# A change to a kernel

A Trainium2 kernel in raw Bass. Each change is traced through the code before it is run; then its result is given, and at the end why.

## The inputs

From the reference program:

~~~python
D_MODEL = 2048
BATCH = 1
SEQ = 256
DEPTH = 1
DEC_BATCH = 8
DEC_SEQ = 1
PAST_LEN = 2048
PAGE_SIZE = 128
POOL_WINDOWS = (2, 4, 8, 16)
POOL_GROUPS = 4
POOL_DIM = D_MODEL
POOL_GC = POOL_DIM // POOL_GROUPS
POOL_BUF = 15
D_INNER = 2 * D_MODEL
SSD_HEAD_DIM = 64
SSD_HEADS = D_INNER // SSD_HEAD_DIM
SSD_GROUPS = 8
SSD_HPG = SSD_HEADS // SSD_GROUPS
D_STATE = 128
CONV_WIDTH = 4
CONV_DIM = D_INNER + 2 * SSD_GROUPS * D_STATE
SSD_CHUNK = 128
N_MEM = 256
MEM_HEADS = 4
MEM_HEAD_DIM = 128
MEM_DIM = MEM_HEADS * MEM_HEAD_DIM
D_FF = -(-8 * D_MODEL // (3 * 256)) * 256
IN_DIM = POOL_DIM + D_INNER + CONV_DIM + SSD_HEADS + 2 * D_MODEL
SPLIT_1 = POOL_DIM
SPLIT_2 = SPLIT_1 + D_INNER
SPLIT_3 = SPLIT_2 + CONV_DIM
SPLIT_4 = SPLIT_3 + SSD_HEADS
SPLIT_5 = SPLIT_4 + D_MODEL
ALPHA = (2 * DEPTH) ** 0.25
BETA = (8 * DEPTH) ** -0.25
LN_EPS = 1e-5
RMS_EPS = 1e-5
kernel_name = 'hybrid_pool_ssd_memory_decoder_step'
~~~

The reference program's inputs, by name, type and shape:

~~~text
x_prompt: float32 [1, 256, 2048]
x_sample: float32 [8, 1, 2048]
mem_prompt: float32 [1, 256, 2048]
state_ssd: float32 [1, 8, 64, 64, 128]
state_conv: float32 [1, 8, 3, 6144]
state_pool: float32 [1, 8, 15, 2048]
cache_mem_k: float32 [1, 8, 256, 4, 128]
cache_mem_v: float32 [1, 8, 256, 4, 128]
w_in: float32 [1, 2048, 16448]
w_pool: float32 [1, 4, 512, 512]
pool_scale: float32 [1, 2048]
w_pool_br: float32 [1, 2048, 2048]
conv_w: float32 [1, 4, 6144]
conv_b: float32 [1, 6144]
dt_bias: float32 [1, 64]
a_log: float32 [1, 64]
d_skip: float32 [1, 64]
ssd_norm_w: float32 [1, 4096]
w_ssd_br: float32 [1, 4096, 2048]
w_out: float32 [1, 2048, 2048]
ln_mix_g: float32 [1, 2048]
ln_mix_b: float32 [1, 2048]
w_mq: float32 [1, 2048, 512]
w_mk: float32 [1, 2048, 512]
w_mv: float32 [1, 2048, 512]
w_mo: float32 [1, 512, 2048]
ln_mem_g: float32 [1, 2048]
ln_mem_b: float32 [1, 2048]
w_ffn_gate: float32 [1, 2048, 5632]
w_ffn_up: float32 [1, 2048, 5632]
w_ffn_down: float32 [1, 5632, 2048]
ln_ffn_g: float32 [1, 2048]
ln_ffn_b: float32 [1, 2048]
~~~

## The kernel

This version passes the check below. Parts that the changes do not touch are left out, as marked.

~~~python
from contextlib import ExitStack, contextmanager
import math
import numpy as np
import concourse.bass as bass
from concourse import mybir
F32 = mybir.dt.float32
F32R = mybir.dt.float32r
ALU = mybir.AluOpType
ACT = mybir.ActivationFunctionType
AX_X = mybir.AxisListType.X
P = 128
D_MODEL = 2048
SEQ = 256
NSAMP = 8
T = SEQ + NSAMP
KT = D_MODEL // P
WINDOWS = (2, 4, 8, 16)
POOL_HIST = 15
GROUPS = 8
HPG = 8
HEADS = 64
D_INNER = 4096
# ... lines 23 to 25 left out
CT = CONV_DIM // P
CPG = CT // GROUPS
XPG = 4
YT = D_INNER // P
N_MEM = 256
MH = 4
MHD = 128
# ... lines 33 to 38 left out
RING = 4
# ... lines 40 to 44 left out
VEC_AT, _at = {}, 0
for _name, _n in VECS:
    VEC_AT[_name] = _at
    _at += _n
NVEC = _at
# ... lines 50 to 57 left out
U_Q = 2 * 4
U_MO = 8
U_F1 = (FT // 2) * 8
# ... lines 61 to 67 stand in the diff
class Tally:
    def __init__(self):
        self.base, self.k, self.per, self.reg = 0, 0, 0, None
    def add(self, n=1):
        self.k += n
        return self.now()
    def now(self, less=0):
        v = self.base + self.k - less
        return v if self.reg is None else self.reg * self.per + v
# ... lines 77 to 81 left out
def rounds(eng, n, tallies, per):
    with eng.Fori(0, n) as i:
        frozen = {}
        for name, p in per.items():
            t = tallies[name]
            t.base, t.k, t.per, t.reg = t.base + t.k, 0, p, i
        for name, t in tallies.items():
            if name not in per:
                frozen[name] = t.k
        yield i
        for name, p in per.items():
            assert tallies[name].k == p, (name, tallies[name].k, p)
        for name, t in tallies.items():
            assert name in per or t.k == frozen.get(name, 0), (name, t.k)
    for name, p in per.items():
        t = tallies[name]
        t.base, t.k, t.reg = t.base + n * p, 0, None
# ... lines 99 to 106 left out
def plan_pooling():
# ... lines 108 to 113 left out
    events, block, unit, item = [], 0, 0, 0
    for kind, i in order:
        e = Event(kind, i, block, unit, item)
        block, unit, item = block + len(e.blocks), e.end, item + e.tiles
# ... lines 118 to 127 left out
def flat(ap):
    return ap.rearrange("p a b -> p (a b)")
def build(nc, a, o):
    ctx = ExitStack()
    with ctx:
        def sem(name):
            return ctx.enter_context(nc.semaphore(name))
# ... lines 135 to 149 left out
        resid = alloc(ctx, "resid", [P, KT, T])
        ident = alloc(ctx, "ident", [P, P])
        ones = alloc(ctx, "ones", [P, P])
        vec = alloc(ctx, "vec", [P, NVEC])
        rc = alloc(ctx, "rc", [P, 4, 16])
        phs = alloc(ctx, "phs", [P, KT, NSAMP])
        eps = alloc(ctx, "eps", [P, 2])
        total = alloc(ctx, "total", [P, T])
        dtxc = alloc(ctx, "dtxc", [P, GROUPS * NSAMP, XPG])
        decc = alloc(ctx, "decc", [P, GROUPS * NSAMP, XPG])
# ... lines 160 to 164 left out
        M = [ctx.enter_context(nc.psum_tensor(f"M{j}", [P, 512], F32)) for j in range(4)]
# ... lines 166 to 169 left out
        yH, yL = overlay(0, yH=([P, YT, T], F32R), yL=([P, YT, T], F32R))
        (zs, cumbc, xdt, BT, CTt, cbm, cmask, E, MM, Btok, bcs, R, cacc, dttok, ncum, wtok, dts, chist) = overlay(
# ... lines 172 to 175 left out
            wtok=([P, 2, HEADS],), dts=([P, YT, 2 * NSAMP],), chist=([P, CT, NSAMP],))
        SG = GROUPS * NSAMP
        KEEP = YB + (2 * KT * T + 4 * T + KT * 23 + 2 * T) * 4
        xsamp, zsamp, bcp, tails = overlay(
            KEEP, xsamp=([P, SG, XPG],), zsamp=([P, SG, XPG],), bcp=([P, SG],), tails=([P, CT, 11],))
        CS, prod = overlay(KEEP + (2 * XPG + 1) * SG * 4, CS=([P, SG, XPG],), prod=([P, XPG, P],))
        sqs = flat(prod[:, 0:2, :]).rearrange("p (s i) -> p s i", i=XPG)
        srstd = prod[:, 2, 0:SG]
        rstd = E[:, 0, 0:SEQ]
        xs = resid[:, 0:XPG, :]
        yg = resid[:, XPG:2 * XPG, :]
        wdt, hist, hpool, S, dAtok, pcol, pxs, ctmp = overlay(
            0, wdt=([P, KT, HEADS],), hist=([P, CT, NSAMP * 3],), hpool=([P, KT, NSAMP, POOL_HIST],),
            S=([HEADS, 8, T],), dAtok=([P, 2, HEADS],), pcol=([HEADS, 4],), pxs=([HEADS, 2 * NSAMP],),
            ctmp=([P, CT, NSAMP],))
        mixH, mixL, tmp, utail, sgA = overlay(
            YB, mixH=([P, KT, T], F32R), mixL=([P, KT, T], F32R), tmp=([P, 4, T],), utail=([P, KT, 23],),
            sgA=([P, 2, T],))
        UT = POOL_HIST + T
        V = flat(resid[:, :, :])[:, XPG * T:XPG * T + 4 * UT].rearrange("p (l j t) -> p l j t", l=2, j=2)
        U_AT = XPG * T + 4 * UT
        U = flat(resid[:, :, :])[:, U_AT:U_AT + 4 * UT].rearrange("p (r j t) -> p r j t", r=2, j=2)
        FST_AT = U_AT + 4 * UT
        fst = flat(resid[:, :, :])[:, FST_AT:FST_AT + XPG * P]
# ... lines 200 to 207 stand in the diff
            memraw=([P, 2, 4 * N_MEM],), PT=([P, 2, 512],), ssT=([P, 2, 32],),
            sP=([32, N_MEM],), sPT=([P, 2, 32],), smx=([P, 9],), snm=([P, 9],), srs=([P, 9],), sri=([P, 9],))
        kc, qT = overlay(YB, kc=([P, MH, NSAMP, N_MEM],), qT=([P, MH, T],))
# ... lines 211 to 221 left out
        scr_bc = nc.dram_tensor("scr_bc", (GROUPS * NSAMP, P), F32, kind="Internal").ap()
        scr_cc = nc.dram_tensor("scr_cc", (GROUPS * NSAMP, P), F32, kind="Internal").ap()
        landed = [sem(f"landed{k}") for k in range(RING)]
        hi_ready, lo_ready, used = sem("hi_ready"), sem("lo_ready"), sem("used")
# ... lines 226 to 232 stand in the diff
            "y3_ready yh_ready yl_ready cum_in bc_out st_in0 st_in1 st_out0 st_out1 fst_out "
            "uraw pool_f mix_hi mix_lo wp_ready sgm br_read res_ready "
            "ln_sum mean_ready cen_ready sqc_ready sqc_used  lsd_ready xn_ready "
            "mem_in0 mem_in1 mem_hi mem_lo kt_ready vn_ready kc_in0 kc_in1 vc_in0 vc_in1 sum_ready smx_ready q_ready sc_ps mx_ready p_ready pn_ready "
            "pt_ps pt_ready o_ps o_hi o_lo ss_ps ss_sb sst_ps sp_exp sp_n spt_ps spt_sb so_ps "
            "h_read h_hi h_lo outs").split()}
# ... lines 239 to 256 left out
        def _(pe):
# ... lines 258 to 266 left out
            def unit(plan):
                u = t["unit"]
                assert u.base % RING == 0 and (u.reg is None or u.per % RING == 0)
                slot = u.k % RING
# ... lines 271 to 345 left out
            def rms():
                pe.wait_ge(s["sq_sum"], t["sq"].add())
                pe.matmul(M[0][:, 0:SEQ], ones[:, :], zs[:, 0, 0:SEQ], start=True, stop=True).then_inc(s["rms_ps"], 1)
# ... lines 349 to 364 left out
            bc_units(SETS[0], before=lambda q: pe.wait_ge(s["x_lo"], q // 4 + 2))
# ... lines 366 to 368 left out
            with rounds(pe, GROUPS - 1, t, dict(unit=U_BCX + U_Z, raw=6, xbc=6, xdt=2, m=8, btok=1, xw=1, sq=1,
                                                z=4, fst=1, sd=1)):
# ... lines 371 to 376 stand in the diff
                    if k >= 4:
                        kind, count = READ[k - 4]
# ... lines 379 to 382 left out
                if e.kind == "in":
                    if e.i < 2:
# ... lines 385 to 390 stand in the diff
                    if e.i == 0:
                        state()
# ... lines 393 to 399 left out
            def branch(H, L, kts, between=None, ready=None):
                pe.wait_ge(s["sgm"], START["sgm"] + t["sgm"].now())
                block_units(xH, xL, KT, SETS[0], between=between)
                pe.wait_ge(s["br_read"], START["br_read"] + t["br_read"].now())
                pe.wait_ge(s["mix_lo"], 2 * KT)
                if ready:
                    ready()
                block_units(H, L, kts, SETS[1])
# ... lines 408 to 414 stand in the diff
                pe.wait_ge(s["yl_ready"], YT)
                pe.wait_ge(s["syl_ready"], 1)
            pe.wait_ge(s["wp_ready"], 12)
# ... lines 418 to 425 stand in the diff
            def project(H, L, kts, pairs=4, first=0, before=None):
                with rounds(pe, pairs, t, dict(unit=2 * kts // 4 * (4 // pairs), res=16 // pairs)):
                    for b in range(8 // pairs):
                        pe.wait_ge(s["res_ready"], t["res"].now() + START["res_ready"] - 2)
                        block_units(H, L, kts, SETS[first + b % 2], before=before)
                        t["res"].add(2)
            def ln_sum():
                pe.wait_ge(s["sum_ready"], t["sum"].add())
                pe.wait_ge(s["res_ready"], t["res"].now() + START["res_ready"])
# ... lines 435 to 447 left out
            pe.wait_ge(s["sgm"], START["sgm"] + t["sgm"].now())
            pe.wait_ge(s["br_read"], START["br_read"] + t["br_read"].now())
# ... lines 450 to 452 left out
            X = G[1][0]
# ... lines 454 to 499 left out
            def values(b, out, between=None):
                for q in range(4):
                    slot = t["unit"].k % RING
# ... lines 503 to 571 left out
        def _(act):
            t = Tallies()
            def step(ins):
                ins.then_inc(act_step, 1)
                act.wait_ge(act_step, t["step"].add())
            def split(n):
                u = t["unit"]
                assert u.base % RING == 0 and (u.reg is None or u.per % RING == 0)
                for _ in range(n):
                    slot = u.k % RING
                    lap = u.base // RING + u.k // RING + 1
                    if u.reg is not None:
                        lap = u.reg * (u.per // RING) + lap
                    act.wait_ge(landed[slot], lap * 16)
                    act.wait_ge(used, u.add())
                    act.activation(whi[:, slot, :], raw[:, slot, :], ACT.Copy).then_inc(hi_ready, 1)
# ... lines 588 to 621 left out
            def group(last=False):
# ... lines 623 to 660 left out
                for i in range(XPG):
                    act.wait_ge(s["y3_ready"], t["y3"].add())
                    yt = t["g"].now() * XPG + i
                    dst = yH[:, yt:yt + 1, 0:SEQ] if isinstance(yt, int) else yH[:, bass.ds(yt, 1), 0:SEQ]
# ... lines 665 to 678 left out
            act.wait_ge(s["dt_u"], 1)
            act.activation(S[:, 6, :], S[:, 5, :], ACT.Ln).then_inc(s["dt_ln"], 1)
            silus(DESTS[0])
            split(1)
            act.wait_ge(s["dt_ready"], 1)
# ... lines 684 to 688 left out
            act.wait_ge(s["w_sum"], 1)
# ... lines 690 to 696 left out
            def high(e):
                for j in range(e.tiles):
# ... lines 699 to 702 left out
                    act.activation(mixH[:, e.tile + j, :], tmp[:, (e.item + j) % 4, :], ACT.Copy).then_inc(s["mix_hi"], 1)
            t["pu"].k = SPLIT_IN_SSD
            pooled = None
            for e in EVENTS:
                n = e.ahead - t["pu"].k
                t["pu"].add(n)
                if e.kind == "in":
# ... lines 710 to 718 left out
                    if e.i == 0:
                        act.wait_ge(s["tails_out"], 16)
                        act.wait_ge(s["fst_free"], GROUPS + 1)
                else:
                    split(n)
                    t["done"].add(2)
                if pooled:
                    high(pooled)
# ... lines 727 to 738 stand in the diff
                    act.activation(sgA[:, j, :], SETS[0][j][:, 0:T], ACT.Sigmoid).then_inc(s["sgm"], 1)
                t["br"].add(2)
            def merge():
                split(8)
                t["done"].add(8)
                i = t["mf"].now()
                for j in range(2):
                    act.wait_ge(s["br_read"], START["br_read"] + t["br"].now(1 - j))
                    act.activation(flat(mixH[:, bass.ds(i + j, 1), :]), tmp[:, j, :], ACT.Copy)\
                       .then_inc(s["mix_hi"], 1)
                t["mf"].add(2)
            with rounds(act, 8, t, dict(unit=8, done=8, br=2)):
# ... lines 751 to 763 stand in the diff
                merge()
            for b in range(8):
                if b % 2:
                    c = b // 2
                    act.wait_ge(s[f"mem_in{c % 2}"], 16 * (c // 2) + 16)
                    act.activation(flat(memH[:, 4 * c:4 * c + 4, :]), memraw[:, c % 2, :], ACT.Copy)\
# ... lines 770 to 772 left out
            def ln_stats(sqb, meanb, splits=0):
                act.wait_ge(s["ln_sum"], t["ln"].add())
                act.activation(meanb[:, :], M[0][:, 0:T], ACT.Copy, scale=1.0 / D_MODEL).then_inc(s["mean_ready"], 1)
# ... lines 776 to 788 left out
            def ln_high(c):
                act.wait_ge(s["xn_ready"], t["xn"].add())
                act.activation(flat(xH[:, 4 * c:4 * c + 4, :]), flat(resid[:, 4 * c:4 * c + 4, :]), ACT.Copy)\
                   .then_inc(s["x_hi"], 1)
            def keys(b):
                finished(4)
                for j in range(2):
                    act.activation(KTm[:, 2 * b + j, :], SETS[b][j][:, 0:N_MEM], ACT.Copy).then_inc(s["kt_ready"], 1)
# ... lines 797 to 801 left out
            def queries(b):
                finished(4)
                for j in range(2):
                    act.activation(qT[:, 2 * b + j, :], SETS[2 + b][j][:, 0:T], ACT.Copy).then_inc(s["q_ready"], 1)
# ... lines 806 to 821 left out
            def exps(h):
                act.wait_ge(s["mx_ready"], h + 1)
                for b in range(2):
                    n = 2 * h + b
                    act.activation(Pe[:, n, :], M[h][:, b * N_MEM:b * N_MEM + N_MEM], ACT.Exp, bias=snm[:, n:n + 1],
                                   scale=MHD ** -0.5, accum_out=srs[:, n:n + 1]).then_inc(s["p_ready"], 1)
# ... lines 828 to 834 left out
            act.activation(sP[:, :], G[1][0][0:32, 64:64 + N_MEM], ACT.Exp, bias=snm[0:32, 8:9],
                           scale=MHD ** -0.5, accum_out=srs[0:32, 8:9]).then_inc(s["sp_exp"], 1)
# ... lines 837 to 905 left out
        def _(dve):
            t = Tallies()
            def step(ins):
                ins.then_inc(dve_step, 1)
                dve.wait_ge(dve_step, t["step"].add())
            def mark(ins):
                ins.then_inc(dve_step, 1)
                return t["step"].add()
            def after(count):
                dve.wait_ge(dve_step, count)
            def split(n):
                u = t["unit"]
                for _ in range(n):
                    slot = u.k % RING
                    dve.wait_ge(hi_ready, u.add())
                    dve.tensor_tensor(wlo[:, slot, :], raw[:, slot, :], whi[:, slot, :].bitcast(F32), ALU.subtract)\
                       .then_inc(lo_ready, 1)
# ... lines 923 to 936 left out
            def conv_block():
# ... lines 938 to 953 left out
                for k in range(CONV_W - 1):
                    for j in range(2):
                        if k:
                            after(marks[j])
                        ins = dve.scalar_tensor_tensor(out=cacc[:, j, 0:SEQ], in0=R[:, j, k:k + SEQ], scalar=w(k, j),
# ... lines 959 to 966 left out
            for k in range(CONV_W - 1):
                dst = chist if k == 0 else ctmp
# ... lines 969 to 977 left out
            dve.tensor_scalar(S[:, 2, :], M[0][0:HEADS, 0:T], pcol[:, 0:1], None, ALU.add).then_inc(s["dt_z"], 1)
# ... lines 979 to 982 left out
            dve.tensor_scalar(S[:, 5, :], S[:, 4, :], 1.0, None, ALU.add).then_inc(s["dt_u"], 1)
            dve.wait_ge(s["dt_u"], 1)
# ... lines 985 to 988 left out
            dve.wait_ge(s["dt_ln"], 1)
# ... lines 990 to 996 left out
            dve.tensor_scalar(S[:, 0, :], S[:, 7, :], pcol[:, 3:4], None, ALU.mult).then_inc(s["dt_ready"], 1)
# ... lines 998 to 1000 left out
            dve.wait_ge(s["dA_tok_ps"], 1)
            dve.tensor_copy(flat(dAtok[:, :, :]), M[1][:, 0:2 * HEADS]).then_inc(s["dA_tok"], 1)
            dve.tensor_copy(flat(dttok[:, :, :]), M[1][:, P:P + 2 * HEADS]).then_inc(s["dA_tok"], 1)
            split(2)
            dve.wait_ge(s["cum_ps"], 1)
            dve.tensor_copy(S[:, 1, 0:SEQ], M[0][0:HEADS, 0:SEQ]).then_inc(s["cum_sb"], 1)
            split(2)
            dve.wait_ge(s["cumt_ps"], 1)
            step(dve.tensor_scalar(flat(ncum[:, :, :]), M[1][:, 256:256 + 2 * HEADS], -1.0, None, ALU.mult))
            dve.tensor_tensor(wtok[:, 0, :], ncum[:, 0, :], M[0][:, 384:384 + HEADS], ALU.add)
            dve.tensor_tensor(wtok[:, 1, :], ncum[:, 1, :], M[0][:, 384:384 + HEADS], ALU.add).then_inc(s["w_sum"], 1)
            finished(4)
            conv_block()
            def heads(h0, parts=(0, 1)):
                if 0 in parts:
                    exponents(h0)
                if 1 in parts:
                    for h in (h0, h0 + 1):
                        m = t["m"]
                        if h >= 3:
                            dve.wait_ge(s["y_done"], m.now(2))
                        dve.wait_ge(s["e_ready"], m.add())
                        dve.tensor_tensor(MM[:, h % 3, :], E[:, h % 2, :], cbm[:, :], ALU.mult).then_inc(s["m_ready"], 1)
            def exponents(h0):
                if h0 == 0:
                    dve.wait_ge(s["cum_in"], t["cum"].add() * 16)
                for h in (h0, h0 + 1):
                    if h >= 2:
                        dve.wait_ge(s["m_ready"], t["m"].now(1 - h % 2))
                    hc = t["g"].now() * HPG + h
                    n = [ncum[:, b, hc:hc + 1] if isinstance(hc, int) else ncum[:, b, bass.ds(hc, 1)] for b in range(2)]
                    dve.tensor_scalar(E[:, h % 2, 0:SEQ], cumbc[:, h, :], n[0], 0.0, ALU.add, ALU.min)
                    dve.tensor_scalar(E[:, h % 2, SEQ:384], cumbc[:, h, P:SEQ], n[1], 0.0, ALU.add, ALU.min)\
                       .then_inc(s["seg_ready"], 1)
            def group(last=False):
                gh = t["g"].now() * HPG
                gx = t["g"].now() * XPG
                per_head = (lambda x, b: x[:, b, gh:gh + HPG]) if isinstance(gh, int) else (
                    lambda x, b: x[:, b, bass.ds(gh, HPG)])
                split(2)
                exponents(0)
                dve.wait_ge(s["xtok_ps"], t["xtok"].add())
                gb = t["g"].now() * NSAMP
                own = (lambda x: x[:, gb:gb + NSAMP]) if isinstance(gb, int) else (lambda x: x[:, bass.ds(gb, NSAMP)])
                dve.tensor_tensor(own(bcp), BT[:, SEQ:T], CTt[:, SEQ:T], ALU.mult).then_inc(s["bcp_ready"], 1)
                for b in range(2):
                    dve.tensor_tensor(xdt[:, b, :].rearrange("p (h c) -> p h c", h=HPG),
                                      M[b][:, :].rearrange("p (h c) -> p h c", h=HPG),
                                      per_head(dttok, b).rearrange("p (h o) -> p h o", o=1).to_broadcast([P, HPG, 64]),
                                      ALU.mult).then_inc(s["xdt_ready"], 1)
# ... lines 1051 to 1061 left out
                dve.wait_ge(s["y_done"], t["m"].now())
                for b in range(2):
                    ins = dve.tensor_tensor(xdt[:, b, :].rearrange("p (h c) -> p h c", h=HPG),
# ... lines 1065 to 1073 left out
                for i in range(XPG):
                    split(1)
                    if i < 2:
                        for k in (2 * i, 2 * i + 1):
                            ins = dve.scalar_tensor_tensor(out=yg[:, k, 0:SEQ], in0=xs[:, k, 0:SEQ],
                                                           scalar=vcol("d_skip", gx + k),
                                                           in1=M[k // 2][:, (k % 2) * SEQ:(k % 2) * SEQ + SEQ],
                                                           op0=ALU.mult, op1=ALU.add)
                            if k == 3:
                                yd = mark(ins)
                    if i == 2:
                        dve.wait_ge(s["z_ready"], t["z"].add(XPG))
                        dve.tensor_copy(rows(zsamp), zs[:, :, SEQ:T])
                        after(yd)
                        for k in range(XPG):
                            dve.tensor_tensor(yg[:, k, 0:SEQ], yg[:, k, 0:SEQ], zs[:, k, 0:SEQ], ALU.mult)\
                               .then_inc(s["y2_ready"], 1)
                for k in (1, 3):
                    dve.wait_ge(s["sq_ready"], t["sq"].add(2))
                    sq_pair = mark(dve.tensor_tensor(zs[:, k - 1, 0:SEQ], zs[:, k - 1, 0:SEQ], zs[:, k, 0:SEQ], ALU.add))
                if not last:
                    t["done"].add(4)
                    conv_block()
                after(sq_pair)
# ... lines 1098 to 1107 left out
                for i in range(XPG):
                    dve.scalar_tensor_tensor(out=yg[:, i, 0:SEQ], in0=yg[:, i, 0:SEQ], scalar=vcol("norm_w", gx + i),
                                             in1=rstd, op0=ALU.mult, op1=ALU.mult).then_inc(s["y3_ready"], 1)
# ... lines 1111 to 1123 left out
            dve.tensor_copy(decc[:, :, :].rearrange("p (g b) i -> p g i b", g=GROUPS),
                            dts[:, :, NSAMP:2 * NSAMP].rearrange("p (g i) b -> p g i b", g=GROUPS))
            with rounds(dve, GROUPS - 1, t, dict(unit=20, done=20, raw=6, m=8, g=1, xtok=1, cb=1,
                                                 z=4, sd=1, yh=4, cum=1, sq=4, step=STEPS)):
                group()
            group(last=True)
            dve.wait_ge(s["tails_out"], 16)
# ... lines 1131 to 1136 stand in the diff
                    dve.tensor_tensor(mixL[:, e.tile + j, :], tmp[:, (e.item + j) % 4, :],
                                      mixH[:, e.tile + j, :].bitcast(F32), ALU.subtract).then_inc(s["mix_lo"], 1)
            def pool_pair(e):
# ... lines 1140 to 1174 left out
            for e in EVENTS:
# ... lines 1176 to 1189 left out
                else:
                    dve.wait_ge(used, t["done"].now() + RING)
                    for j in range(4):
# ... lines 1193 to 1218 stand in the diff
                for j in range(2):
# ... lines 1220 to 1238 stand in the diff
                   .then_inc(s["sy_ready"], 1)
                step(dve.tensor_tensor(by_group(CS), by_group(CS), per_tile("norm_w"), ALU.mult))
                dve.wait_ge(s["ssd_ready"], 1)
                step(dve.reciprocal(srstd, srstd))
                dve.tensor_tensor(CS[:, :, :], CS[:, :, :], per_sample(srstd), ALU.mult).then_inc(s["sy_ready"], 1)
            def samples_low():
                dve.wait_ge(s["syh_ready"], 1)
                dve.tensor_tensor(yL[:, :, SEQ:T].rearrange("p (g i) b -> p g i b", g=GROUPS),
                                  CS[:, :, :].rearrange("p (g b) i -> p g i b", g=GROUPS),
                                  yH[:, :, SEQ:T].rearrange("p (g i) b -> p g i b", g=GROUPS).bitcast(F32), ALU.subtract)\
                   .then_inc(s["syl_ready"], 1)
            def merge():
                i = t["mh"].now()
                dve.wait_ge(s["sgm"], START["sgm"] + t["sg"].add(2))
                finished(12)
                for j in range(2):
                    r = flat(resid[:, bass.ds(i + j, 1), :])
                    step(dve.tensor_tensor(tmp[:, j, :], SETS[1][j][:, 0:T], sgA[:, j, :], ALU.mult))
                    dve.tensor_tensor(tmp[:, j, :], tmp[:, j, :], r, ALU.add).then_inc(s["br_read"], 1)
                    t["br"].add()
                for j in range(2):
                    dve.wait_ge(s["mix_hi"], t["mh"].add() + 2 * KT)
# ... lines 1261 to 1269 stand in the diff
            merge()
            with rounds(dve, 7, t, dict(unit=12, done=12, sg=2, br=2, step=2, mh=2)):
                split(12)
                merge()
            def residual(b, units, first=0, sets=2, parts=False):
                finished(units)
                marks = []
                for j in range(2):
                    k = 2 * b + j
                    x = xH[:, k, :].bitcast(F32) if parts else resid[:, k, :]
                    ins = dve.scalar_tensor_tensor(out=resid[:, k, :], in0=x, scalar=ALPHA,
# ... lines 1281 to 1285 left out
                for j in range(2):
                    k = 2 * b + j
                    if parts:
                        after(marks[j])
                        dve.scalar_tensor_tensor(out=resid[:, k, :], in0=xL[:, k, :].bitcast(F32), scalar=ALPHA,
                                                 in1=resid[:, k, :], op0=ALU.mult, op1=ALU.add).then_inc(s["res_ready"], 1)
# ... lines 1292 to 1294 left out
                for j in range(1 if b == 0 else 0, 2):
                    dve.wait_ge(s["res_ready"], t["rr"].now(1 - j) + START["res_ready"])
                    if b or j == 0:
                        after(t["step"].now())
                    ins = dve.tensor_tensor(total[:, :], total[:, :] if b else resid[:, 0, :], resid[:, 2 * b + j, :], ALU.add)
# ... lines 1300 to 1387 left out
            def states(r, c):
                dve.wait_ge(s[f"st_in{c}"], t[f"s_in{c}"].add() * 16)
                for b in range(2):
                    dve.wait_ge(s["out_ready"], t["out"].add())
                    for i in range(XPG):
                        col = decc[:, bass.ds(r * 4 + (2 * c + b), 1), i:i + 1].rearrange("p a b -> p (a b)")
                        ins = dve.scalar_tensor_tensor(out=st[:, c, b, i, :], in0=st[:, c, b, i, :], scalar=col,
                                                       in1=outer[:, b, i, :], op0=ALU.mult, op1=ALU.add)
                    ins.then_inc(s["st_done"], 1)
            for n, with_states in ((16, True), (FT // 2 - 16, False)):
                extra = dict(out=4, s_in0=1, s_in1=1) if with_states else {}
                with rounds(dve, n, t, dict(unit=8, done=8, sg=2, h=2, **extra)) as r:
# ... lines 1400 to 1411 left out
                    for j in range(2):
                        dve.wait_ge(s["h_hi"], START["h_hi"] + t["h"].add())
# ... lines 1414 to 1423 left out
        def _(pool):
# ... lines 1425 to 1430 left out
            for dst, src in misc:
                pool.dma_start(dst, src).then_inc(in_misc, 16)
            pool.dma_start(o["pass_conv"], a["state_conv"][:, 1:CONV_W - 1, :]).then_inc(s["outs"], 16)
            pool.dma_start(o["pass_pool"], a["state_pool"][:, 1:POOL_HIST, :]).then_inc(s["outs"], 16)
            pool.wait_ge(s["cum_sb"], 1)
# ... lines 1436 to 1443 left out
            def alone(semaphore, count):
                pool.wait_ge(semaphore, count)
                pool.sem_inc(s["pool_past"], 1)
            with rounds(pool, GROUPS, t, {}) as g:
                alone(s["seg_ready"], g * HPG + START["seg_ready"])
                pool.dma_start(flat(cumbc[:, :, :]), scr_cum[bass.ds(g * HPG, HPG), :].rearrange(
                    "(o h) l -> o (h l)", o=1).to_broadcast([P, HPG * SEQ])).then_inc(s["cum_in"], 16)
                alone(s["bc_rows"], g + 1)
                pool.dma_start(scr_bc[bass.ds(g * NSAMP, NSAMP), :], bcs[:, 0:P]).then_inc(s["bc_out"], 16)
                pool.dma_start(scr_cc[bass.ds(g * NSAMP, NSAMP), :], bcs[:, P:2 * P]).then_inc(s["bc_out"], 16)
                alone(s["fst_ready"], g + 1)
                pool.dma_start(o["new_ssd_p"][bass.ds(g, 1)].rearrange("g p c -> (g p) c"), fst[:, :])\
                    .then_inc(s["fst_out"], 16)
                alone(s["bc_out"], g * 32 + 32)
                alone(s["fst_out"], g * 16 + 16)
                pool.sem_inc(s["fst_free"], 1)
            pool.wait_ge(s["conv_done"], CT)
# ... lines 1461 to 1480 stand in the diff
                    pool.wait_ge(s["mem_lo"], c - 1)
                pool.dma_start(memraw[:, c % 2, :], a["memT"][:, c * 4 * N_MEM:(c + 1) * 4 * N_MEM])\
                    .then_inc(s[f"mem_in{c % 2}"], 16)
            pool.wait_ge(s["ln_sum"], 1)
            pool.wait_ge(s["outs"], 48)
            HALF = 2 * NSAMP * N_MEM
            for half in range(2):
                pool.dma_start(kc[:, 2 * half:2 * half + 2].rearrange("p h b m -> p (h b m)"),
                               a["kc"][:, half * HALF:(half + 1) * HALF]).then_inc(s[f"kc_in{half}"], 16)
            for half in range(2):
                pool.wait_ge(s["ss_ps"], 2 * half + 2)
                pool.dma_start(vc[:, 2 * half:2 * half + 2].rearrange("p h b m d -> p (h b m d)"),
                               a["vc"][:, half * HALF:(half + 1) * HALF]).then_inc(s[f"vc_in{half}"], 16)
            pool.wait_ge(s["kt_ready"], MH)
            pool.dma_start(o["mem_k"], flat(KTm[:, :, :])).then_inc(s["kv_out"], 16)
            pool.wait_ge(s["vn_ready"], 4)
            pool.dma_start(o["mem_v"], flat(Vn[:, :, :])).then_inc(s["kv_out"], 16)
            pool.wait_ge(s["x_lo"], 12)
            def load_pair(r, c):
# ... lines 1500 to 1502 left out
                pool.dma_start(bcb[:, c, :], scr_bc[bass.ds(r * 4 + 2 * c, 2), :].rearrange(
                    "(o b) n -> o (b n)", o=1).to_broadcast([P, 2 * P])).then_inc(s[f"b_in{c}"], 16)
# ... lines 1505 to 1515 left out
            for c in range(2):
                pool.wait_ge(s["st_done"], 15 * 4 + 2 * c + 2 + START["st_done"])
                store_pair(15, c)
            for c in range(4):
                pool.wait_ge(s["xn_ready"], 8 + c + 1)
                pool.dma_start(o["yT"][:, c * 4 * T:(c + 1) * 4 * T], flat(resid[:, 4 * c:4 * c + 4, :]))\
                    .then_inc(s["outs"], 16)
            pool.wait_ge(s["outs"], 16 * 7)
            pool.wait_ge(s["scr_out"], 32)
            pool.wait_ge(s["bc_out"], 32 * GROUPS)
            pool.wait_ge(s["st_out0"], 16 * 16)
            pool.wait_ge(s["st_out1"], 16 * 16)
            pool.wait_ge(s["fst_out"], 16 * GROUPS)
# ... lines 1529 to 1550 left out
def kernel(**inputs):
# ... lines 1552 to 1579 left out
    d_skip = np.repeat(x["d_skip"][0], 64).reshape(YT, P).T
# ... lines 1581 to 1607 left out
    outs = {
# ... lines 1609 to 1613 left out
    ins = {n: nc.dram_tensor(f"in_{n}", v.shape, mybir.dt.from_np(v.dtype), kind="ExternalInput").ap() for n, v in arrays.items()}
# ... lines 1615 to 1621 left out
    utail = r["utail"].reshape(P, KT, 23).transpose(2, 1, 0).reshape(23, D_MODEL)
# ... lines 1623 to 1631 left out
~~~

## The check

Each version is built for the chip and then run in the instruction-level simulator with its race detector on. The run must end, and the outputs must be finite and agree with the reference within bounds. A version can fail by a data race, a semaphore race, a deadlock, NaN or inf, wrong values, a read of memory that it has not written, or a refusal by the build. The simulator fills memory that was never written with NaN and refuses most reads of bytes that still belong to an earlier tile.

## Change 1, to the kernel above

~~~diff
--- before.py
+++ after.py
@@ -61,7 +61,7 @@
 U_F2 = 8 * (FT // 4)
 N_MISC = 9
 START = {"sgm": 1, "br_read": 1, "h_read": 1, "h_hi": 1, "seg_ready": 1, "res_ready": 3,
-         "fst_free": 1, "st_done": 3, "ss_used": 1}
+         "fst_free": 1, "st_done": 3}
 STEPS = 23
 SPLIT_IN_SSD = 14
 N_UNITS = GROUPS * (U_BCX + U_Z) + U_UP + U_POOL + U_BRA + U_BRB + U_OUT + U_MEM + U_Q + U_MO + U_F1 + U_F2
@@ -200,8 +200,9 @@
         assert U_AT >= 2 * XPG * T and FST_AT + XPG * P <= KT * T
         sS = [tmp[:, 0:2, :].rearrange("p a b -> p (a b)")[:, 0:XPG * P],
               tmp[:, 2:4, :].rearrange("p a b -> p (a b)")[:, 0:XPG * P],
-              resid[:, KT - 2:KT, :].rearrange("p a b -> p (a b)")[:, 0:XPG * P]]
-        sC = [total[:, q * P:q * P + P] for q in range(2)]
+              resid[:, KT - 2:KT, :].rearrange("p a b -> p (a b)")[:, 0:XPG * P],
+              resid[:, KT - 4:KT - 2, :].rearrange("p a b -> p (a b)")[:, 0:XPG * P]]
+        sC = [total[:, 0:P], total[:, P:2 * P], flat(utail[:, :, :])[:, 0:P], flat(utail[:, :, :])[:, P:2 * P]]
         sq, KTm, Vn, mean, lrstd, memH, memL, memraw, PT, ssT, sP, sPT, smx, snm, srs, sri = overlay(
             0, sq=([P, 2, 4 * T],), KTm=([P, MH, N_MEM],), Vn=([P, 2, MEM_DIM],), mean=([P, T],),
             lrstd=([P, T],), memH=([P, KT, N_MEM], F32R), memL=([P, KT, N_MEM], F32R),
@@ -226,7 +227,7 @@
         in_x, in_misc = [sem(f"in_x{c}") for c in range(4)], sem("in_misc")
         act_step, dve_step = sem("act_step"), sem("dve_step")
         s = {n: sem(n) for n in (
-            "fst_free bcp_ready ss_in0 ss_in1 ss_in2 sc_in0 sc_in1 ss_used bc_ps ssq_ready ssq_ps ssd_ready sy_ready syh_ready syl_ready b_in0 b_in1 pool_past seg_ready w_sum y2_ready kv_out tails_out x_hi x_lo dt_psum dt_z dt_exp dt_u dt_ln dt_ready dA_tok_ps dA_tok cum_ps cum_sb cumt_ps "
+            "fst_free bcp_ready ss_in0 ss_in1 ss_in2 ss_in3 sc_in0 sc_in1 sc_in2 sc_in3 ss_used bc_ps sy_base ssq_ready ssq_ps ssd_ready sy_ready syh_ready syl_ready b_in0 b_in1 pool_past seg_ready w_sum y2_ready kv_out tails_out x_hi x_lo dt_psum dt_z dt_exp dt_u dt_ln dt_ready dA_tok_ps dA_tok cum_ps cum_sb cumt_ps "
             "pre_exp pre_done scr_out dts_in ones_set "
             "raw_ready conv_done xbc_ready xtok_ps btok_ps btok_sb bc_rows cb_ps xdt_ready e_ready m_ready "
             "y_done xw_ready st_ps fst_ready z_ready out_ready st_done sq_ready sq_sum rms_ps sd_ready "
@@ -371,6 +372,8 @@
                 z_blocks()
                 bcx_blocks()
             z_blocks()
+            pe.wait_ge(s["bcp_ready"], GROUPS)
+            pe.matmul(M[3][:, 384:384 + SG], ones[:, :], bcp[:, :], start=True, stop=True).then_inc(s["bc_ps"], 1)
             for e in EVENTS:
                 sets = [SETS[k % 4] for k in e.blocks]
                 for k in e.blocks:
@@ -385,6 +388,7 @@
                         pe.wait_ge(s["z_ready"], t["z"].add(2))
                     if e.i == 2:
                         pe.wait_ge(s["fst_ready"], t["fst"].add())
+                        pe.wait_ge(s["sy_base"], 1)
                     if e.i == 3:
                         pe.wait_ge(s["sd_ready"], t["sd"].add())
                     block_units(xH, xL, KT, sets[0])
@@ -408,7 +412,7 @@
                 t["sgm"].add(2)
                 t["br_read"].add(2)
             def sample_squares(q):
-                if q == 2:
+                if q == 0:
                     pe.wait_ge(s["ssq_ready"], 1)
                     pe.matmul(M[0][:, 0:XPG * SG], ones[:, :], sqs.rearrange("p s i -> p (s i)"), start=True, stop=True)                        .then_inc(s["ssq_ps"], 1)
             def y_complete():
@@ -418,8 +422,6 @@
             with rounds(pe, 8, t, dict(unit=8, sgm=2, br_read=2)):
                 branch(mixH, mixL, KT)
             pe.wait_ge(s["wp_ready"], KT)
-            pe.wait_ge(s["bcp_ready"], GROUPS)
-            pe.matmul(M[1][:, 0:SG], ones[:, :], bcp[:, :], start=True, stop=True).then_inc(s["bc_ps"], 1)
             branch(yH, yL, YT, between=sample_squares, ready=y_complete)
             with rounds(pe, 7, t, dict(unit=12, sgm=2, br_read=2)):
                 branch(yH, yL, YT)
@@ -727,12 +729,17 @@
                 pooled = e if e.kind == "in" else None
                 if e.kind == "proj":
                     high(e)
-            def gate(samples=False):
-                split(2 if samples else 4)
-                if samples:
-                    act.wait_ge(s["sy_ready"], 1)
-                    act.activation(sqs, CS[:, :, :], ACT.Square).then_inc(s["ssq_ready"], 1)
-                    split(2)
+            def sample_norm():
+                act.wait_ge(s["ssq_ps"], 1)
+                act.wait_ge(s["sy_ready"], 2)
+                act.activation(srstd, srstd, ACT.Sqrt, scale=1.0 / (XPG * P), bias=eps[:, 0:1]).then_inc(s["ssd_ready"], 1)
+                act.wait_ge(s["sy_ready"], 3)
+                act.activation(yH[:, :, SEQ:T].rearrange("p (g i) b -> p g i b", g=GROUPS),
+                               CS[:, :, :].rearrange("p (g b) i -> p g i b", g=GROUPS), ACT.Copy).then_inc(s["syh_ready"], 1)
+            def gate(norm=None):
+                split(4)
+                if norm:
+                    norm()
                 finished(4)
                 act.wait_ge(s["br_read"], START["br_read"] + t["br"].now())
                 for j in range(2):
@@ -751,13 +758,9 @@
                 gate()
                 split(4)
                 t["done"].add(4)
-            gate(samples=True)
-            act.wait_ge(s["ssq_ps"], 1)
-            act.wait_ge(s["sy_ready"], 2)
-            act.activation(srstd, srstd, ACT.Sqrt, scale=1.0 / (XPG * P), bias=eps[:, 0:1]).then_inc(s["ssd_ready"], 1)
-            act.wait_ge(s["sy_ready"], 3)
-            act.activation(yH[:, :, SEQ:T].rearrange("p (g i) b -> p g i b", g=GROUPS),
-                           CS[:, :, :].rearrange("p (g b) i -> p g i b", g=GROUPS), ACT.Copy).then_inc(s["syh_ready"], 1)
+            act.wait_ge(s["sy_ready"], 1)
+            act.activation(sqs, CS[:, :, :], ACT.Square).then_inc(s["ssq_ready"], 1)
+            gate(norm=sample_norm)
             merge()
             with rounds(act, 7, t, dict(unit=12, done=12, br=2, mf=2)):
                 gate()
@@ -1131,6 +1134,18 @@
             dve.wait_ge(s["yl_ready"], YT)
             last = dve.memset(U[:, :, :, 0:POOL_HIST], 0.0)
             step(last)
+            def per_tile(name):
+                at = VEC_AT[name]
+                return vec[:, at:at + YT].rearrange("p (g o i) -> p g o i", o=1, i=XPG).to_broadcast([P, GROUPS, NSAMP, XPG])
+            def by_group(x):
+                return x[:, :, :].rearrange("p (g b) i -> p g b i", g=GROUPS)
+            def per_sample(x):
+                return x.rearrange("p (s o) -> p s o", o=1).to_broadcast([P, SG, XPG])
+            dve.wait_ge(s["bc_ps"], 1)
+            base = mark(dve.tensor_tensor(by_group(xsamp), by_group(xsamp), per_tile("d_skip"), ALU.mult))
+            step(dve.tensor_tensor(CS[:, :, :], dtxc[:, :, :], per_sample(M[3][:, 384:384 + SG]), ALU.mult))
+            after(base)
+            dve.tensor_tensor(xsamp[:, :, :], xsamp[:, :, :], CS[:, :, :], ALU.add).then_inc(s["sy_base"], 1)
             def low(e):
                 for j in range(e.tiles):
                     dve.wait_ge(s["mix_hi"], e.item + j + 1)
@@ -1193,26 +1208,19 @@
                         dve.tensor_scalar(tmp[:, (e.item + j) % 4, :], SETS[e.blocks[j // 2] % 4][j % 2][:, 0:T],
                                           vcol("pool_scale", e.tile + j), None, ALU.mult).then_inc(s["wp_ready"], 1)
                     low(e)
-            def readout(u):
-                dve.wait_ge(s[f"ss_in{u % 3}"], t[f"ssi{u % 3}"].add() * 16)
-                dve.wait_ge(s[f"sc_in{u % 2}"], t[f"sci{u % 2}"].add() * 16)
-                dve.wait_ge(s["ss_used"], START["ss_used"] + t["row"].now())
-                done = mark(dve.tensor_tensor(prod[:, :, :], sS[u % 3].rearrange("p (i n) -> p i n", i=XPG),
-                                              sC[u % 2].rearrange("p (o n) -> p o n", o=1).to_broadcast([P, XPG, P]), ALU.mult))
+            def readout(u, slot):
+                dve.wait_ge(s[f"ss_in{slot}"], t[f"ssi{slot}"].add() * 16)
+                dve.wait_ge(s[f"sc_in{u % 4}"], t[f"sci{u % 4}"].add() * 16)
+                after(t["step"].now())
+                dve.tensor_tensor(prod[:, :, :], sS[slot].rearrange("p (i n) -> p i n", i=XPG),
+                                  sC[u % 4].rearrange("p (o n) -> p o n", o=1).to_broadcast([P, XPG, P]), ALU.mult)\
+                   .then_inc(s["ss_used"], 1)
                 split(1)
-                after(done)
-                dve.tensor_reduce(flat(CS[:, bass.ds(t["row"].add() - 1, 1), :]), prod[:, :, :], AX_X, ALU.add)\
-                   .then_inc(s["ss_used"], 1)
-            def per_tile(name):
-                at = VEC_AT[name]
-                return vec[:, at:at + YT].rearrange("p (g o i) -> p g o i", o=1, i=XPG).to_broadcast([P, GROUPS, NSAMP, XPG])
-            def by_group(x):
-                return x[:, :, :].rearrange("p (g b) i -> p g b i", g=GROUPS)
-            def per_sample(x):
-                return x.rearrange("p (s o) -> p s o", o=1).to_broadcast([P, SG, XPG])
-            with rounds(dve, 8, t, dict(unit=8, done=8, sg=2, br=2, step=8, row=8, ssi0=3, ssi1=3, ssi2=2, sci0=4, sci1=4)):
-                for u in range(8):
-                    readout(u)
+                row = t["row"].now()
+                dst = CS[:, row:row + 1, :] if isinstance(row, int) else CS[:, bass.ds(row, 1), :]
+                dve.wait_ge(s["ss_used"], t["row"].add())
+                mark(dve.tensor_reduce(flat(dst), prod[:, :, :], AX_X, ALU.add))
+            def gated():
                 i = t["br"].now()
                 dve.wait_ge(s["sgm"], START["sgm"] + t["sg"].add(2))
                 finished(8)
@@ -1220,19 +1228,18 @@
                     dve.tensor_tensor(flat(resid[:, bass.ds(i + j, 1), :]), SETS[1][j][:, 0:T], sgA[:, j, :], ALU.mult)\
                        .then_inc(s["br_read"], 1)
                     t["br"].add()
-            def samples_y():
-                dve.wait_ge(s["bc_ps"], 1)
-                dve.wait_ge(s["ss_used"], SG + START["ss_used"])
-                a_ = mark(dve.tensor_tensor(by_group(xsamp), by_group(xsamp), per_tile("d_skip"), ALU.mult))
-                b_ = mark(dve.tensor_tensor(CS[:, :, :], CS[:, :, :], decc[:, :, :], ALU.mult))
-                after(a_)
-                c_ = mark(dve.tensor_tensor(prod[:, 0:2, :].rearrange("p a b -> p (a b)").rearrange("p (s i) -> p s i", i=XPG),
-                                            dtxc[:, :, :], per_sample(M[1][:, 0:SG]), ALU.mult))
-                after(b_)
-                d_ = mark(dve.tensor_tensor(CS[:, :, :], CS[:, :, :], xsamp[:, :, :], ALU.add))
-                after(d_)
-                step(dve.tensor_tensor(CS[:, :, :], CS[:, :, :], sqs, ALU.add))
-                dve.tensor_tensor(CS[:, :, :], CS[:, :, :], zsamp[:, :, :], ALU.mult).then_inc(s["sy_ready"], 1)
+            with rounds(dve, GROUPS - 1, t, dict(unit=8, done=8, sg=2, br=2, step=8, row=8, **{f"ssi{k}": 2 for k in range(4)},
+                                                 **{f"sci{k}": 2 for k in range(4)})):
+                for u in range(NSAMP):
+                    readout(u, u % 4)
+                gated()
+            for u in range(NSAMP):
+                readout(u, u % 3)
+            after(t["step"].now())
+            step(dve.tensor_tensor(CS[:, :, :], CS[:, :, :], decc[:, :, :], ALU.mult))
+            step(dve.tensor_tensor(CS[:, :, :], CS[:, :, :], xsamp[:, :, :], ALU.add))
+            dve.tensor_tensor(CS[:, :, :], CS[:, :, :], zsamp[:, :, :], ALU.mult).then_inc(s["sy_ready"], 1)
+            gated()
             def samples_mean():
                 dve.wait_ge(s["ssq_ps"], 1)
                 dve.tensor_reduce(srstd, M[0][:, 0:XPG * SG].rearrange("p (s i) -> p s i", i=XPG), AX_X, ALU.add)\
@@ -1261,9 +1268,7 @@
                     m = lambda x: flat(x[:, bass.ds(i + j, 1), :])
                     dve.tensor_tensor(m(mixL), tmp[:, j, :], m(mixH).bitcast(F32), ALU.subtract)\
                        .then_inc(s["mix_lo"], 1)
-            split(1)
-            samples_y()
-            split(3)
+            split(4)
             samples_mean()
             samples_low()
             split(8)
@@ -1461,20 +1466,25 @@
             pool.dma_start(o["tails"], flat(tails[:, :, :])).then_inc(s["tails_out"], 16)
             pool.wait_ge(s["pool_f"], KT)
             pool.dma_start(o["utail"], flat(utail[:, :, :])).then_inc(s["outs"], 16)
-            def load_sample(row, pair, half, u):
-                pool.dma_start(sS[u % 3], a["state_ssd"][bass.ds(pair, 1), :, half * XPG * P:(half + 1) * XPG * P]
-                               .rearrange("g p c -> (g p) c")).then_inc(s[f"ss_in{u % 3}"], 16)
-                pool.dma_start(sC[u % 2], scr_cc[bass.ds(row, 1), :].to_broadcast([P, P])).then_inc(s[f"sc_in{u % 2}"], 16)
+            def load_sample(row, pair, u, slot):
+                pool.dma_start(sS[slot], a["state_ssd"][bass.ds(pair, 1), :, u % 2 * XPG * P:(u % 2 + 1) * XPG * P]
+                               .rearrange("g p c -> (g p) c")).then_inc(s[f"ss_in{slot}"], 16)
+                pool.dma_start(sC[u % 4], scr_cc[bass.ds(row, 1), :].to_broadcast([P, P])).then_inc(s[f"sc_in{u % 4}"], 16)
             pool.wait_ge(s["mix_lo"], 2 * KT)
-            for u in range(2):
-                load_sample(u, u // 2, u % 2, u)
-            with rounds(pool, GROUPS - 1, t, {}) as g:
-                for u in range(2, NSAMP + 2):
-                    alone(s["ss_used"], g * NSAMP + (u - 1 + START["ss_used"]))
-                    load_sample(g * NSAMP + u, g * 4 + u // 2, u % 2, u % NSAMP)
-            for u in range(2, NSAMP):
-                pool.wait_ge(s["ss_used"], (GROUPS - 1) * NSAMP + u - 1 + START["ss_used"])
-                load_sample((GROUPS - 1) * NSAMP + u, (GROUPS - 1) * 4 + u // 2, u % 2, u)
+            pool.wait_ge(s["outs"], 48)
+            for u in range(4):
+                load_sample(u, u // 2, u, u)
+            with rounds(pool, GROUPS - 2, t, {}) as g:
+                for u in range(4, NSAMP + 4):
+                    alone(s["ss_used"], g * NSAMP + (u - 3))
+                    load_sample(g * NSAMP + u, g * 4 + u // 2, u % NSAMP, u % 4)
+            done, last = (GROUPS - 2) * NSAMP, (GROUPS - 1) * NSAMP
+            for u in range(4, NSAMP):
+                pool.wait_ge(s["ss_used"], done + u - 3)
+                load_sample(done + u, (GROUPS - 2) * 4 + u // 2, u, u % 4)
+            for u in range(NSAMP):
+                pool.wait_ge(s["ss_used"], last + max(u - 2, u % 3 - 3))
+                load_sample(last + u, (GROUPS - 1) * 4 + u // 2, u, u % 3)
             pool.wait_ge(s["mix_lo"], 3 * KT)
             for c in range(4):
                 if c >= 2:
~~~

### Trace

1. Hunks in order.
 - START loses `ss_used`.
 - sS gains slot 3 (`resid[:, KT - 4:KT - 2, :]`) and sC gains two slots in utail.
 - New semaphores are ss_in3, sc_in2, sc_in3 and sy_base.
 - PE: the bcp matmul moves to `M[3][:, 384:384 + SG]` before EVENTS, a sy_base wait appears at e.i == 2, sample_squares fires at q == 0, and the M[1] matmul goes.
 - ACT: Square comes before the gate, and the sqrt and yH copy go inside the gate as sample_norm.
 - DVE: base terms go into xsamp before EVENTS. readout signals ss_used from its multiply. There are seven rolled rounds plus one unrolled group, samples_y is inlined, and split(1)+split(3) becomes split(4).
 - Pool: four-deep prefetch, with three slots for the last group.

2. Does slot 3 overlay something live? T = 264, so tiles 12 and 13 start at element 3168 and sS[3] covers 3168..3680. UT = 279, U_AT = 1056+1116 = 2172, U ends at 3288, and fst covers 3288..3800. Slot 3 therefore covers the end of U and most of fst. The fst store is finished: the earlier Pool loop waits `alone(s["fst_out"], g * 16 + 16)`. For U, Pool has passed `pool.wait_ge(s["pool_f"], KT)` and `pool.wait_ge(s["mix_lo"], 2 * KT)`. The last low() comes after all pooling on DVE, and its inputs went through PE. The exact U reads are left out, but those two waits stand after the pooling.

3. Does gated() overwrite slot 3 too early? Round g writes resid tiles 2g and 2g+1. Rounds 0..5 write tiles 0..11. Round 6 writes 12 and 13 after its eight readouts; the u = 7 readout waits on its own multiply through `dve.wait_ge(s["ss_used"], t["row"].add())`. The last group uses u % 3, so nothing reloads tiles 12 and 13. It reads slot 2 (tiles 14 and 15) before its gated() writes them. Closed.

4. utail as sC[2] and sC[3]: 16*23 = 368 elements, and 256 are needed. The store of utail is the third `outs` increment, after pass_conv and pass_pool, so `pool.wait_ge(s["outs"], 48)` requires all three full counts. Later increments are the yT stores at the end, so 48 cannot be met otherwise.

5. Pool counts.
 - Units 0..3 load at once into free slots.
 - g = 0, u = 4 waits ss_used 1, and slot 0 was read by unit 0.
 - g = 3, u = 7 waits 28: row 31, pair 15, and slot 3 was last read by row 27, count 28.
 - g = 5, u = 11 waits 48: row 51, pair 25, half 1.
 - Then rows 52..55 wait 49..52, with pairs 26 and 27.
 - Last group: u = 0 waits 54, while row 52 freed slot 0 at 53. u = 1 waits 55 against 54. u = 2 waits 56 against 55.
 - u = 3 waits 57: row 56 freed sS[0] at 57, and row 55 freed sC[3] at 56.
 - u = 4..7 wait 58..61; the slot owners are rows 57..60, freed at 58..61. sC slots are freed no later.

6. Could a slot's semaphore mix two DMAs? A reload follows the multiply of that slot, and the multiply waited for the full previous 16. Each of the ssi and sci tallies gains 2 per round. After seven rounds they stand at 14, and the last group adds 3, 3, 2 to ssi0..2. The rolled assertions hold: unit 8, row 8, step 8 (one mark per readout; gated has none), sg 2, br 2.

7. prod hazards: the multiply comes after `after(t["step"].now())`, which covers the previous reduce. The reduce waits ss_used = row+1, incremented by that multiply. The START offset is gone from every printed use, and Pool and DVE count from 0. The code that applies START is left out; iterating over the dictionary would simply omit ss_used.

8. Base terms: CS starts after xsamp, zsamp and bcp, so it overlays tails. `dve.wait_ge(s["tails_out"], 16)` stands before it. CS is written, stepped, then read; `after(base)` covers xsamp. The multiply has one PSUM input, which is legal. The later read of xsamp is many instructions away, but PE waits sy_base at e.i == 2 and DVE later waits on PE results, so order exists.

9. M[3] columns 384..447: who else touches that bank? PE writes the sum, and DVE reads it after group(last). If events reach M[3] at the third block, `pe.wait_ge(s["sy_base"], 1)` comes before it, beside the fst_ready wait for the state's bank. Blocks 0 and 1 use SETS[0] and SETS[1], which are separate from M: branch blocks in SETS[0] have the M[0] square matmul placed between them. state() at e.i == 0 runs after the bcp matmul; its bank is on a left-out line. If it were M[3], its 512 columns would destroy the sums. The printed lines do not show it, so this stays a residual risk. A start=True there clears bits and not data.

10. Does the sy_base wait deadlock? DVE needs bc_ps, tails_out and yl_ready. bc_ps needs bcp_ready = 8, incremented early in group(last). PE reaches that matmul after z_blocks and likely needs nothing from event splits. State and rms for the last group come before or at events 0 and 1, ahead of the new wait. No cycle.

11. Branch change: DVE emits sy_ready 1 after the last eight readouts and before gated(), so from ACT it needs only hi_ready of those units. ACT supplies them in its eighth round, then waits sy_ready 1 and squares. PE then meets ssq_ready at q == 0 and writes M[0]. M[0] was last used by events, closed by `pe.wait_ge(s["wp_ready"], KT)`. sqs overlays prod, whose last reduce was waited for by the `after` before the decc multiply.

12. Continuing: ACT split(4), then sample_norm waits ssq_ps and sy_ready 2. DVE finishes gated() (its sgm came in ACT's eighth gate), split(4), then samples_mean. ssd_ready from ACT frees DVE, sy_ready 3 frees ACT, and syh_ready frees samples_low. PE waits syl_ready in y_complete after the x block. ACT needs no later PE work inside the norm. Whether `between` is called with 0 stands in block_units, left out; `values` also takes a between over `for q in range(4)`, and nothing printed excludes 0.

13. Ring counts: ACT still splits 4 then 8, and DVE 4 then 8, so bases stay multiples of 4 before the seven rounds.

14. Weighing: no printed line yields a fault. The riskiest new access is the DMA into resid tiles 12 and 13 over U and fst, closed by the mix_lo and fst_out waits. Next is M[3] column 384, closed against events by the sy_base wait but dependent on state()'s unseen bank. The forecast is a pass.

Verdict before the run: it passes the check (chance of passing: 77 in 100).

### Result

The version deadlocked.

~~~text
DeadlockException: Deadlock detected!
simulate(): machine quiescent with 17 timeline(s) still parked — deadlock:
  core 0 I-10741: parked on SemWait { wait: SyncWait { sync_type: semaphore, id: 192, ant_name: Some("pool_f"), wait_mode: sem_ge_imm, wait_value: Some(16), wait_reg: None }, receive_overhead_ns: 8 }
  core 0 I-11055: parked on SemWait { wait: SyncWait { sync_type: semaphore, id: 105, ant_name: Some("lo_ready"), wait_mode: sem_ge_reg, wait_value: None, wait_reg: Some("SP_tmp_71") }, receive_overhead_ns: 0 }
  core 0 I-1556: parked on SemWait { wait: SyncWait { sync_type: semaphore, id: 126, ant_name: Some("sy_base"), wait_mode: sem_ge_imm, wait_value: Some(1), wait_reg: None }, receive_overhead_ns: 12 }
  core 0 I-6539: parked on SemWait { wait: SyncWait { sync_type: semaphore, id: 106, ant_name: Some("used"), wait_mode: sem_ge_imm, wait_value: Some(173), wait_reg: None }, receive_overhead_ns: 8 }
  core 0 I-8889: parked on SemWait { wait: SyncWait { sync_type: semaphore, id: 104, ant_name: Some("hi_ready"), wait_mode: sem_ge_imm, wait_value: Some(173), wait_reg: None }, receive_overhead_ns: 7 }
[cut]
~~~

## Trying a fix

The cut message shows PE parked on `sy_base` at 1, ACT on `used` at 173 and DVE on `hi_ready` at 173. `used` likely starts at RING, so 8*20 group units and two event blocks of 4 make 160+8+4 = 172; unit 173 needs event 2's first unit. PE's new `pe.wait_ge(s["sy_base"], 1)` stands before that block. DVE raises `sy_base` only after group(last), which likely splits to 160+SPLIT_IN_SSD = 174. PE, ACT and DVE wait in a ring. Step 10 missed those splits. The wait protects M[3] and must stay. A repair must free M[3] before DVE needs unit 173. The base terms cannot all move, since CS covers tails. Copying the sum into the spent bcp at i == 2, before the split, needs only `bc_ps`.

~~~diff
--- before.py
+++ after.py
@@ -1076,4 +1076,7 @@
                 dve.tensor_copy(rows(xsamp), xs[:, :, SEQ:T])
                 for i in range(XPG):
+                    if last and i == 2:
+                        dve.wait_ge(s["bc_ps"], 1)
+                        dve.tensor_copy(bcp[:, :], M[3][:, 384:384 + SG]).then_inc(s["sy_base"], 1)
                     split(1)
                     if i < 2:
@@ -1142,9 +1145,9 @@
             def per_sample(x):
                 return x.rearrange("p (s o) -> p s o", o=1).to_broadcast([P, SG, XPG])
-            dve.wait_ge(s["bc_ps"], 1)
+            dve.wait_ge(s["sy_base"], 1)
             base = mark(dve.tensor_tensor(by_group(xsamp), by_group(xsamp), per_tile("d_skip"), ALU.mult))
-            step(dve.tensor_tensor(CS[:, :, :], dtxc[:, :, :], per_sample(M[3][:, 384:384 + SG]), ALU.mult))
+            step(dve.tensor_tensor(CS[:, :, :], dtxc[:, :, :], per_sample(bcp[:, :]), ALU.mult))
             after(base)
-            dve.tensor_tensor(xsamp[:, :, :], xsamp[:, :, :], CS[:, :, :], ALU.add).then_inc(s["sy_base"], 1)
+            step(dve.tensor_tensor(xsamp[:, :, :], xsamp[:, :, :], CS[:, :, :], ALU.add))
             def low(e):
                 for j in range(e.tiles):
~~~

PE issues the sum right after the last z blocks, whose results DVE needs at i == 2 anyway, so the copy should not wait on event 2. `sy_base` then orders M[3]'s reuse and DVE's read of bcp; the final add gets a step. The risks are the left-out split counts, which could put unit 173 before i == 2, state() using M[3], and later faults the deadlock hid. They weigh less than the closed ring. Chance of passing: 74 in 100.

The patched version passed the check.

The run confirms that the ring is gone and shows no second fault; the patched version was not run on a chip. The patch cures the fault, at the price of one more copy and a `bc_ps` wait inside the last group. The claim "cannot all move" is false: only the product that uses `CS` as scratch meets `tails`, and with other free scratch all could move; which bytes are free at that point rests on left-out lines. The split positions and the start of `used` were guesses at left-out lines. That the wait on `sy_base` must stay to protect `M[3]` also rests on left-out lines, since the banks of `SETS` are not printed.

## Why change 1 failed

The deciding rule comes from the code: each engine's stream waits in order, and a slot is reused only after `used`. Before the change, the bcp matmul stood after `pe.wait_ge(s["wp_ready"], KT)`, behind all events, and PE had no `sy_base` wait at `e.i == 2`, so event 2 could free slots while DVE was still in its last group. The debugging page of the Trainium skill counts unsatisfiable waits as a hang, so a chip would hang too (not run).

The trace in hindsight. Step 10 failed. Its clause that PE "needs nothing from event splits" does not hold even for reaching the `bc_ps` matmul, and its conclusion "No cycle" is false. It did not ask whether the splits let DVE reach the end of `group(last=True)` while PE stands at `e.i == 2`.

The printed `SPLIT_IN_SSD = 14`, `t["pu"].k = SPLIT_IN_SSD`, `RING = 4` and `act.wait_ge(used, u.add())` point to it: 14 event units are split ahead, while 8 consumed plus 4 ring slots allow 12. The parked waits agree: 160 + 12 units are split, and ACT and DVE both stand at unit 173.

Step 13 checked only that bases are multiples of 4, not how far the splits run ahead of PE. Step 14's "no printed line yields a fault" falls with step 10.

Step 9 also gave a poor reason: the `M[0]` square matmul comes much later and suggests at most that `SETS[0]` is not `M[0]`; it says nothing of `M[3]` or `SETS[1]`. Its open question on `M[3]` applies equally to the patched version, which keeps that matmul and passes.

To carry over. When a consumer of a ring gains a wait on an engine that also prepares the ring's units, count the units that engine must prepare before it signals, against those consumed before the wait plus the ring depth. Here 14 exceeded 8 + 4.
